# A change to a kernel

A Trainium2 kernel in Tile. Each change is traced through the code before it is run; then its result is given, and at the end why.

## The inputs

From the reference program:

~~~python
D_MODEL = 1024
BATCH = 1
SEQ = 1024
DEPTH = 1
N_META = 16
LEAD = 128
PAD = LEAD - N_META
EPS = 1e-6
GLA_HEADS = 4
GLA_DK = D_MODEL // 2
GLA_DV = D_MODEL
GLA_HK = GLA_DK // GLA_HEADS
GLA_HV = GLA_DV // GLA_HEADS
GLA_RANK = 16
GLA_NORMALIZER = 16.0
GLA_CHUNK = 64
SWA_HQ = 16
SWA_HKV = 2
SWA_HD = 64
SWA_GRP = SWA_HQ // SWA_HKV
SWA_WINDOW = 128
SWA_BLOCK = 128
SSD_DINNER = 2 * D_MODEL
SSD_HEADDIM = 64
SSD_HEADS = SSD_DINNER // SSD_HEADDIM
SSD_GROUPS = 4
SSD_HPG = SSD_HEADS // SSD_GROUPS
SSD_DSTATE = 128
SSD_CONV = 4
SSD_CHUNK = 128
SSD_XBC = SSD_DINNER + 2 * SSD_GROUPS * SSD_DSTATE
N_BRANCH = 3
D_FF = 4 * D_MODEL
IN_SIZES = (GLA_DK, GLA_DK, GLA_DV, GLA_DV, GLA_RANK,
            SWA_HQ * SWA_HD, SWA_HKV * SWA_HD, SWA_HKV * SWA_HD,
            SSD_DINNER, SSD_XBC, SSD_HEADS,
            N_BRANCH * D_MODEL)
N_IN = sum(IN_SIZES)
kernel_name = "hybrid_gla_swa_ssd_gated_merge"
_first_inputs = setup_inputs
~~~

The reference program's inputs, by name, type and shape:

~~~text
x: float32 [1, 1024, 1024]
meta_tokens: float32 [16, 1024]
norm_mix: float32 [1, 1024]
w_in: float32 [1, 1024, 12592]
b_gate: float32 [1, 3072]
gla_w_gate_up: float32 [1, 16, 512]
gla_b_gate_up: float32 [1, 512]
gla_norm: float32 [1, 256]
swa_sinks: float32 [1, 16]
ssd_conv_w: float32 [1, 4, 3072]
ssd_conv_b: float32 [1, 3072]
ssd_dt_bias: float32 [1, 32]
ssd_A_log: float32 [1, 32]
ssd_D: float32 [1, 32]
ssd_norm: float32 [1, 2048]
w_branch_gla: float32 [1, 1024, 1024]
w_branch_swa: float32 [1, 1024, 1024]
w_branch_ssd: float32 [1, 2048, 1024]
w_out: float32 [1, 1024, 1024]
norm_mlp: float32 [1, 1024]
w_mlp_in: float32 [1, 1024, 4096]
w_mlp_out: float32 [1, 4096, 1024]
final_norm: float32 [1024]
~~~

## The kernel

This version passes the check below. Parts that the changes do not touch are left out, as marked.

~~~python
from contextlib import ExitStack
import concourse.bass as bass
import concourse.tile as tile
from concourse import mybir
from concourse.masks import make_identity
from concourse._compat import with_exitstack
F32 = mybir.dt.float32
F32R = mybir.dt.float32r
U32 = mybir.dt.uint32
AF = mybir.ActivationFunctionType
ALU = mybir.AluOpType
PSUM = bass.MemoryType.PSUM
DRAM = bass.MemoryType.DRAM
P = 128
D = 1024
KD = D // P
SEQ = 1024
NM = 16
T = NM + SEQ
NT = SEQ // P
EPS = 1e-6
GQ, GK, GV, GR, GLR = 0, 512, 1024, 2048, 3072
SQ, SK, SV = 3088, 4112, 4240
MZ, MX, MDT, GATE = 4368, 6416, 9488, 9520
MB, MC = MX + 2048, MX + 2560
PIECES = ((0, 346), (346, 346), (692, 348))
CONV_PIECES = ((0, 346), (342, 350), (688, 352))
HALVES = ((NM, 512), (NM + 512, 512))
NEG = -1e38
ZA = 2
FG, FS, FE = (1, 1, 1, 0), (1, 1, 1, 0), (2, 1, 1, 1)
HP = 600
def up(ap, axis, shape):
    return ap.unsqueeze(axis).broadcast_to(shape)
@with_exitstack
def hybrid_layer_kernel(ctx, tc, x, meta_tokens, norm_mix, w_in, b_gate, gla_w_gate_up, gla_b_gate_up,
# ... lines 37 to 40 left out
    sub, add, mult, amax, amin = ALU.subtract, ALU.add, ALU.mult, ALU.max, ALU.min
# ... lines 42 to 45 left out
    const = ctx.enter_context(tc.tile_pool(name="const", bufs=1))
    wp = ctx.enter_context(tc.tile_pool(name="wp", bufs=2))
    dram = ctx.enter_context(tc.tile_pool(name="dram", bufs=1, space=DRAM))
    p1 = ctx.enter_context(ExitStack())
    acc = p1.enter_context(tc.tile_pool(name="acc", bufs=2, space=PSUM))
    sm = ctx.enter_context(tc.tile_pool(name="sm", bufs=4))
    def acc_tile():
        return acc.tile([P, 512], F32, tag="acc", name="acc_ps")
    def bank(pool, tag, bufs):
        return pool.tile([P, 512], F32, tag=tag, name=f"ps_{tag}", bufs=bufs)
    def bank_pool(name):
        return tc.tile_pool(name=name, bufs=1, space=PSUM, reuse_waits="tile")
    ident = const.tile([P, P], F32, name="ident")
    make_identity(nc, ident)
    mhalf = const.tile([P, 8], F32, name="mhalf")
    nc.gpsimd.memset(mhalf, -0.5)
    causal = const.tile([P, P], F32, name="causal")
# ... lines 63 to 66 left out
    def rstd_of(ss, n, name, rows=P, cols=1):
        ms = sm.tile([P, 8], F32, tag="ms", name="ms")
        nc.vector.tensor_scalar(ms[:rows, :cols], ss, 1.0 / n, EPS, op0=mult, op1=add)
        rs = sm.tile([P, 8], F32, tag="rs", name=name)
        nc.gpsimd.tensor_tensor(rs[:rows, :cols], ms[:rows, :cols], mhalf[:rows, :cols], ALU.pow)
        return rs[:rows, :cols]
    vec_src = ((norm_mix, 8), (norm_mlp, 8), (gla_norm, 2), (ssd_norm, 16), (b_gate, 24),
               (gla_b_gate_up, 4), (ssd_conv_b, 24))
    NV = sum(n for _, n in vec_src)
    vecs = const.tile([P, NV], F32, name="vecs")
    cw = const.tile([P, 4, 24], F32, name="cw")
    with tc.tile_pool(name="ld", bufs=1) as ld, bank_pool("bld") as bk:
        rows = ld.tile([P, P], F32, name="vrows")
        r0 = 0
        for src, n in vec_src:
            nc.scalar.dma_start(rows[r0:r0 + n, :], src[0].rearrange("(k p) -> k p", p=P))
            r0 += n
        ps = bank(bk, "a", 2)
        nc.tensor.transpose(out=ps[:, :NV], in_=rows[:NV, :], identity=ident[:NV, :NV])
        nc.vector.tensor_copy(vecs, ps[:, :NV])
        rows2 = ld.tile([P, P], F32, name="vrows2")
        nc.scalar.dma_start(rows2[:96, :], ssd_conv_w[0].rearrange("j (k p) -> (j k) p", p=P))
        ps = bank(bk, "a", 2)
# ... lines 90 to 93 left out
    for nm, (_, n) in zip(("nmix", "nmlp", "ngla", "nssd", "bgate", "bgk", "cb"), vec_src):
        offs[nm] = r0
        r0 += n
    def vec(nm, i):
        return vecs[:, offs[nm] + i:offs[nm] + i + 1]
    ogla = [dram.tile([2, P, SEQ], F32R, name=f"ogla{i}") for i in range(8)]
    oswa = dram.tile([2, D, SEQ], F32R, name="oswa")
    ossd = [dram.tile([2, P, SEQ], F32R, name=f"ossd{i}") for i in range(16)]
    gated = [dram.tile([P, SEQ], F32, name=f"gate{i}") for i in range(24)]
    zd = [dram.tile([SEQ, 512], F32, name=f"zd{i}") for i in range(4)]
    acs_d = dram.tile([32, SEQ], F32, name="acs_d")
    dec_d = dram.tile([32, NT], F32, name="dec_d")
    def w_split(loads, cols):
        raw = wp.tile([P, 2048], F32, tag="raw", name="w_raw")
        loads(raw)
        hi = wp.tile([P, 2048], F32R, tag="whi", name="w_hi")
        lo = wp.tile([P, 2048], F32R, tag="wlo", name="w_lo")
        nc.scalar.copy(hi[:, :cols], raw[:, :cols])
        nc.vector.tensor_tensor(lo[:, :cols], raw[:, :cols], hi[:, :cols].bitcast(F32), sub)
        return hi, lo
    def w_cols(view, ranges):
        tot = sum(n for _, n in ranges)
        def loads(raw):
            rv = raw[:, :KD * tot].rearrange("p (k c) -> p k c", k=KD)
            o = 0
            for c, n in ranges:
                nc.sync.dma_start(rv[:, :, o:o + n], view[:, :, c:c + n])
                o += n
        hi, lo = w_split(loads, KD * tot)
        return (hi[:, :KD * tot].rearrange("p (k c) -> p k c", k=KD),
                lo[:, :KD * tot].rearrange("p (k c) -> p k c", k=KD))
    def mm3(ps, pairs):
        n = len(pairs)
        for i, (lh, ll, rh, rl) in enumerate(pairs):
            nc.tensor.matmul(ps, lhsT=lh, rhs=rh, start=(i == 0), stop=False)
            nc.tensor.matmul(ps, lhsT=lh, rhs=rl, start=False, stop=False)
            nc.tensor.matmul(ps, lhsT=ll, rhs=rh, start=False, stop=(i == n - 1))
    def evac_split(hi, lo, ps, scale):
        nc.scalar.activation(hi, ps, AF.Copy, scale=scale)
        nc.vector.scalar_tensor_tensor(out=lo, in0=ps, scalar=scale, in1=hi.bitcast(F32), op0=mult, op1=sub)
    with p1:
        hp = p1.enter_context(tc.tile_pool(name="hp", bufs=1, side="right"))
        fp = p1.enter_context(tc.tile_pool(name="fp", bufs=2, side="right"))
        hh = [hp.tile([P, T], F32R, name=f"hh{k}") for k in range(KD)]
        hl = [hp.tile([P, T], F32R, name=f"hl{k}") for k in range(KD)]
        def fm(w, off, width, pieces, evac):
            whi, wlo = w
            for c0, n in pieces:
                ps = acc_tile()
                mm3(ps[:width, :n], [(whi[:, k, off:off + width], wlo[:, k, off:off + width],
                                      hh[k][:, c0:c0 + n], hl[k][:, c0:c0 + n]) for k in range(KD)])
                evac(ps[:width, :n], c0, n)
        def tm(w, off, width, c0, n):
            whi, wlo = w
            ps = acc_tile()
            o = ps[:n, :width]
            for k in range(KD):
                h_h, h_l = hh[k][:, c0:c0 + n], hl[k][:, c0:c0 + n]
                nc.tensor.matmul(o, lhsT=h_h, rhs=whi[:, k, off:off + width], start=(k == 0), stop=False)
                nc.tensor.matmul(o, lhsT=h_h, rhs=wlo[:, k, off:off + width], start=False, stop=False)
                nc.tensor.matmul(o, lhsT=h_l, rhs=whi[:, k, off:off + width], start=False, stop=(k == KD - 1))
            return o
        def zgen(g):
            for i in range(2):
                w = w_cols(w_in_v, ((MZ + g * 512 + i * 256, 256),))
                for t in range(NT):
                    st = fp.tile([P, 256], F32, tag="zs", name="zst")
                    nc.scalar.activation(st, tm(w, 0, 256, NM + t * P, P), AF.Silu)
                    nc.sync.dma_start(zd[g][t * P:(t + 1) * P, i * 256:(i + 1) * 256], st)
                    yield
        def ggen():
            for i in range(12):
                w = w_cols(w_in_v, ((GATE + i * 256, 256),))
                for j in range(2):
                    for piece in HALVES:
                        def ev(ps, c0, n, ct=2 * i + j):
                            st = fp.tile([P, 512], F32, tag="gs", name="gst")
                            nc.scalar.activation(st, ps, AF.Identity, bias=vec("bgate", ct))
                            nc.sync.dma_start(gated[ct][:, c0 - NM:c0 - NM + n], st)
                        fm(w, j * P, P, (piece,), ev)
                yield
        zfillers = [zgen(g) for g in range(4)]
        gfiller = ggen()
        def run(it, n):
            for _ in range(n):
                if next(it, 0) == 0:
                    return
        def zfill(n, g=0):
            run(zfillers[g], n)
        def fill(n):
            run(gfiller, n)
        with tc.tile_pool(name="n1", bufs=4) as n1, bank_pool("bn1") as bk:
            def norm_rows(src, rows, nm):
                xt = n1.tile([P, D], F32, tag="xt", name="xt")
                nc.sync.dma_start(xt[:rows], src)
                h = n1.tile([P, D], F32, tag="h", name="h", bufs=6)
                ss = sm.tile([P, 1], F32, tag="ss", name="ss")
                nc.scalar.activation(h[:rows], xt[:rows], AF.Square, accum_out=ss[:rows])
                rs = rstd_of(ss[:rows], D, "rs1", rows)
                nc.vector.tensor_scalar(h[:rows], xt[:rows], rs, None, op0=mult)
                return h
            def half(b):
                hs = [norm_rows(x2d[t * P:(t + 1) * P, :], P, t) for t in range(4 * b, 4 * b + 4)]
                c0, n = HALVES[b]
                for k in range(KD):
                    ps = bank(bk, "a", 6)
                    for t in range(4):
                        nc.tensor.transpose(out=ps[:, t * P:(t + 1) * P], in_=hs[t][:, k * P:(k + 1) * P],
                                            identity=ident)
                    evac_split(hh[k][:, c0:c0 + n], hl[k][:, c0:c0 + n], ps, vec("nmix", k))
# ... lines 204 to 206 left out
            for k in range(KD):
                ps = bank(bk, "a", 6)
                nc.tensor.transpose(out=ps[:, :NM], in_=hm[:NM, k * P:(k + 1) * P], identity=ident[:NM, :NM])
                evac_split(hh[k][:, :NM], hl[k][:, :NM], ps[:, :NM], vec("nmix", k))
            half(1)
            zfill(ZA)
        def gla():
            gc = es.enter_context(tc.tile_pool(name="gc", bufs=1, reuse_waits="tile"))
            gp = es.enter_context(tc.tile_pool(name="gp", bufs=1, reuse_waits="tile"))
            bk = es.enter_context(bank_pool("bgla"))
            wup = gc.tile([16, 512], F32, name="wup")
            nc.scalar.dma_start(wup, gla_w_gate_up[0])
            reset = gc.tile([P, T], F32, name="reset")
# ... lines 220 to 223 left out
            for i in range(3):
                a = gc.tile([P, P], F32, name=f"at{i}")
                nc.gpsimd.memset(a, 0.0)
                ats.append(a)
            for h in range(4):
                z = gp.tile([P, T], F32, tag="z", name="z")
                az = gp.tile([P, T], F32, tag="az", name="az")
# ... lines 231 to 239 left out
                G = gp.tile([P, T], F32, tag="G", name="G")
# ... lines 241 to 247 left out
                eg = gp.tile([P, SEQ], F32, tag="az", name="eg")
                nc.scalar.activation(eg, G[:, NM:], AF.Exp, scale=s16)
                kst = gp.tile([P, 8, 2, 64], F32, tag="kst", name="kst")
                kx = gp.tile([P, 8, 2, 64], F32, tag="kx", name="kx")
                ka = gp.tile([P, 8, 64], F32, tag="ka", name="ka")
                km = gp.tile([P, NM], F32, tag="km", name="km")
# ... lines 254 to 263 left out
                dab = gp.tile([P, 8], F32, tag="dab", name="dab")
# ... lines 265 to 267 left out
                vm = gp.tile([NM, 256], F32, tag="vm", name="vm")
                nc.scalar.copy(vm, tm(wv, 0, 256, 0, NM))
                for t in range(NT):
                    vtt = gp.tile([P, 256], F32, tag="vt", name="vt", bufs=8)
# ... lines 272 to 275 left out
                for t in range(NT):
                    rtt = gp.tile([P, 256], F32, tag="rt", name="rt", bufs=8)
# ... lines 278 to 280 left out
                kT = gp.tile([P, T], F32, tag="z", name="kT")
                def ek(ps, c0, n):
                    nc.scalar.copy(kT[:, c0:c0 + n], ps)
# ... lines 284 to 289 left out
                qd = gp.tile([P, SEQ], F32, tag="qd", name="qd")
                def eq(ps, c0, n):
                    nc.vector.scalar_tensor_tensor(out=qd[:, c0 - NM:c0 - NM + n], in0=ps, scalar=float(P) ** -0.5,
                                                   in1=eg[:, c0 - NM:c0 - NM + n], op0=mult, op1=mult)
                fm(wqk, P, P, HALVES, eq)
                qdr = qd.rearrange("p (a b t) -> p a b t", b=2, t=64)
                qx = gp.tile([P, 8, 2, 64], F32, tag="qx", name="qx")
                nc.gpsimd.tensor_copy(qx[:, :, 0, :], qdr[:, :, 0, :])
                nc.vector.tensor_tensor(qx[:, :, 1, :], qdr[:, :, 1, :], up(egr[:, :, 0, 63], 2, s8), mult)
                ktm = gp.tile([P, 8, P], F32, tag="ktm", name="ktm")
                for b in range(2):
                    ps = bank(bk, "tr", 2)
# ... lines 302 to 305 left out
                kmt = gp.tile([NM, P], F32, tag="kmt", name="kmt")
                ps = bank(bk, "tr", 2)
                nc.tensor.transpose(out=ps[:NM, :P], in_=km, identity=ident)
                nc.scalar.copy(kmt, ps[:NM, :P])
                fill(FG[h])
# ... lines 311 to 314 left out
                S = gp.tile([P, 256], F32, tag="S", name="S", bufs=2)
                nc.vector.tensor_copy(S, ps[:, :256])
                ogs = []
                for p in range(8):
# ... lines 319 to 331 left out
                    if p < 7:
                        psS = bank(bk, "S", 1)
                        nc.tensor.matmul(psS[:, :256], lhsT=ktm[:, p, :], rhs=vt[p], start=True, stop=True)
                        S2 = gp.tile([P, 256], F32, tag="S", name="S", bufs=2)
                        nc.vector.scalar_tensor_tensor(out=S2, in0=S, scalar=dab[:, p:p + 1], in1=psS[:, :256],
                                                       op0=mult, op1=add)
                        S = S2
                    og = gp.tile([P, 256], F32, tag="og", name="og", bufs=5)
                    ss = sm.tile([P, 1], F32, tag="ss", name="gss")
# ... lines 341 to 344 left out
                    if p % 4 == 3:
                        for c in range(2):
                            ps = bank(bk, "tr", 2)
# ... lines 348 to 350 left out
                            st = gp.tile([P, 2, 512], F32R, tag="st", name="gst", bufs=2)
# ... lines 352 to 355 left out
        def swa():
            sc = es.enter_context(tc.tile_pool(name="sc", bufs=1, reuse_waits="tile"))
            sp = es.enter_context(tc.tile_pool(name="sp", bufs=2, reuse_waits="tile"))
            bk = es.enter_context(bank_pool("bswa"))
            sinks = sc.tile([P, 16], F32, name="sinks")
            nc.scalar.dma_start(sinks, swa_sinks[0].partition_broadcast(P))
            m1 = sc.tile([P, 256], F32, name="m1")
            m0 = sc.tile([P, 144], F32, name="m0")
            nc.gpsimd.memset(m1, 0.0)
            nc.gpsimd.memset(m0, 0.0)
            def sel(ap, n, base, cm, step):
                nc.gpsimd.affine_select(out=ap, in_=ap, pattern=[[step, n]], compare_op=ALU.is_ge, fill=NEG,
                                        base=base, channel_multiplier=cm)
# ... lines 369 to 373 left out
            kT = sp.tile([P, T], F32, tag="pe", name="skT")
            vT = sp.tile([P, T], F32, tag="pe", name="svT")
# ... lines 376 to 378 left out
            for s in range(2):
                src, oth = slice(64 * s, 64 * s + 64), slice(64 - 64 * s, 128 - 64 * s)
                kh = sc.tile([P, T], F32R, name=f"kh{s}")
                kl = sc.tile([P, T], F32R, name=f"kl{s}")
# ... lines 383 to 387 left out
            vv = [sc.tile([P, NT, P], F32R, name=f"vv{s}") for s in range(2)]
            vvm = [sc.tile([NM, P], F32R, name=f"vvm{s}") for s in range(2)]
            def vsplit(dst, ps, s):
                nc.scalar.copy(dst[..., 0:64], ps[..., 64 * s:64 * s + 64])
                nc.vector.tensor_tensor(dst[..., 64:128], ps[..., 64 * s:64 * s + 64], dst[..., 0:64].bitcast(F32), sub)
# ... lines 393 to 404 left out
            for s in range(2):
                kh, kl = kk[s]
                for jg in range(2):
                    h0 = 8 * s + 4 * jg
                    w = w_cols(w_in_v, ((SQ + h0 * 64, 256),))
                    qq = [sp.tile([P, SEQ], F32R, tag="qq", name="qq", bufs=6) for _ in range(4)]
                    for j in range(2):
                        def ev(ps, c0, n, j=j):
                            c = slice(c0 - NM, c0 - NM + n)
                            q0, q1 = qq[2 * j][:, c], qq[2 * j + 1][:, c]
                            nc.scalar.activation(q0[0:64], ps[0:64], AF.Copy, scale=0.125)
                            nc.scalar.activation(q1[64:128], ps[64:128], AF.Copy, scale=0.125)
                            nc.vector.scalar_tensor_tensor(out=q0[64:128], in0=ps[0:64], scalar=0.125,
                                                           in1=q0[0:64].bitcast(F32), op0=mult, op1=sub)
                            nc.vector.scalar_tensor_tensor(out=q1[0:64], in0=ps[64:128], scalar=0.125,
                                                           in1=q1[64:128].bitcast(F32), op0=mult, op1=sub)
# ... lines 421 to 425 left out
        def swa_block(sp, bk, sinks, m0, m1, kh, kl, vv, vvm, qq, h0, b):
# ... lines 427 to 431 left out
            pe = sp.tile([P, 4, 256], F32, tag="pe", name="pe")
            mxs = sp.tile([P, 4], F32, tag="mxs", name="mxs")
            zs = sp.tile([P, 4], F32, tag="zs", name="zs")
# ... lines 435 to 445 left out
            es_ = sp.tile([P, 4], F32, tag="es", name="es")
# ... lines 447 to 453 left out
            nc.vector.reciprocal(zs, zs)
            nc.gpsimd.tensor_tensor(pe[:, :, :nk], pe[:, :, :nk], up(zs, 2, [P, 4, nk]), mult)
            pso = bank(bk, "o", 2)
            for ip, (k0, n, v) in enumerate(parts):
# ... lines 458 to 460 left out
                pT = sp.tile([P, 2, 512], F32R, tag="pT", name="pT", bufs=3)
# ... lines 462 to 466 left out
            t = sp.tile([64, 512], F32, tag="ot", name="ot")
            nc.scalar.copy(t, pso[64:128])
            nc.vector.tensor_tensor(t, pso[0:64], t, add)
            st = sp.tile([64, 2, 512], F32R, tag="st", name="sst", bufs=1)
# ... lines 471 to 476 left out
        def ssd(g):
            CH = 512
            zfill(1000, g)
            BF = ep.tile([P, T], F32, tag="BF", name="BF")
            CF = ep.tile([P, T], F32, tag="CF", name="CF")
            BT = ep.tile([P, NT + 1, P], F32, tag="BT", name="BT")
            xT = ep.tile([P, NT + 1, CH], F32, tag="xT", name="xT")
            def conv(w, off, ct, dst):
                def ev(ps, c0, n):
                    lead = 4 if c0 else 0
                    d0, m = c0 + lead, n - lead
                    nc.scalar.activation(dst[:, d0:d0 + m], ps[:, lead:], AF.Identity, scale=cw[:, 3, ct:ct + 1],
                                         bias=vec("cb", ct))
                    for j in range(2, -1, -1):
                        sh = 3 - j
                        o = 0 if lead else sh
                        d = dst[:, d0 + o:d0 + m]
                        nc.vector.scalar_tensor_tensor(out=d, in0=ps[:, lead + o - sh:n - sh], scalar=cw[:, j, ct:ct + 1],
                                                       in1=d, op0=mult, op1=add)
                    nc.scalar.activation(dst[:, d0:d0 + m], dst[:, d0:d0 + m], AF.Silu)
                fm(w, off, P, CONV_PIECES, ev)
            def to_tm(src, dst, c0):
                ps = bank(bk, "tr", 2)
                nc.tensor.transpose(out=ps[:NM, :P], in_=src[:, 0:NM], identity=ident)
                nc.vector.tensor_copy(dst[:NM, NT, c0:c0 + P], ps[:NM, :P])
                for b in range(2):
                    ps = bank(bk, "tr", 2)
                    for i in range(4):
                        t = 4 * b + i
                        nc.tensor.transpose(out=ps[:, i * P:(i + 1) * P], in_=src[:, NM + t * P:NM + (t + 1) * P],
                                            identity=ident)
                    nc.scalar.copy(dst[:, 4 * b:4 * b + 4, c0:c0 + P], ps.rearrange("p (a t) -> p a t", a=4))
            for i in range(2):
                w = w_cols(w_in_v, ((MX + g * CH + i * 256, 256),))
                for j in range(2):
                    xF = ep.tile([P, T], F32, tag="xF", name="xF", bufs=3)
                    conv(w, j * P, 4 * g + 2 * i + j, xF)
                    to_tm(xF, xT, (2 * i + j) * P)
            w = w_cols(w_in_v, ((MB + g * P, P), (MC + g * P, P)))
# ... lines 516 to 518 left out
            s3 = [P, 8, 64]
            def r3(ap):
                return ap.rearrange("p (h c) -> p h c", h=8)
            def tcol(t, a, rows=P):
                return up(tms[:rows, t, a * 32 + 8 * g:a * 32 + 8 * g + 8], 2, [rows, 8, 64])
            xe = ep.tile([P, CH], F32, tag="xe", name="xe", bufs=2)
            nc.vector.tensor_tensor(r3(xe[:NM]), r3(xT[:NM, NT, :]), tcol(NT, 3, NM), mult)
            ps = bank(bk, "y", 3)
            nc.tensor.matmul(ps, lhsT=BT[:NM, NT, :], rhs=xe[:NM], start=True, stop=True)
            S = ep.tile([P, CH], F32, tag="S", name="S", bufs=2)
            nc.vector.tensor_copy(S, ps)
            yns = []
            fill(FE[g])
            hpr = tc.high_priority(offset=HP)
            hpr.__enter__()
            for c in range(NT):
                cs = slice(NM + c * P, NM + (c + 1) * P)
                ab = ep.tile([P, 8, P], F32, tag="ab", name="ab", bufs=2)
                nc.gpsimd.dma_start(ab, acs_d[8 * g:8 * g + 8, c * P:(c + 1) * P].partition_broadcast(P))
                zt = ep.tile([P, CH], F32, tag="zt", name="zt", bufs=2)
                nc.gpsimd.dma_start(zt, zd[g][c * P:(c + 1) * P, :])
                psC = bank(bk, "cb", 1)
                nc.tensor.matmul(psC[:, :P], lhsT=BF[:, cs], rhs=CF[:, cs], start=True, stop=True)
                cb = ep.tile([P, P], F32, tag="cb", name="cb", bufs=2)
                nc.vector.tensor_tensor(cb, psC[:, :P], causal, mult)
                for h in range(8):
                    nc.vector.tensor_scalar(ab[:, h, :], ab[:, h, :], tms[:, c, 32 + 8 * g + h:32 + 8 * g + h + 1], 0.0,
                                            op0=sub, op1=amin)
                nc.scalar.activation(ab, ab, AF.Exp)
                nc.vector.tensor_tensor(ab, ab, up(cb, 1, [P, 8, P]), mult)
                xd = ep.tile([P, CH], F32, tag="xd", name="xd", bufs=2)
                nc.vector.tensor_tensor(r3(xd), r3(xT[:, c, :]), tcol(c, 0), mult)
                psD = bank(bk, "y", 3)
                for h in range(8):
                    nc.tensor.matmul(psD[:, h * 64:(h + 1) * 64], lhsT=ab[:, h, :], rhs=xd[:, h * 64:(h + 1) * 64],
                                     start=True, stop=True)
                psY = bank(bk, "y", 3)
                nc.tensor.matmul(psY, lhsT=CF[:, cs], rhs=S, start=True, stop=True)
                y = ep.tile([P, CH], F32, tag="y", name="y", bufs=2)
                nc.gpsimd.tensor_tensor(r3(y), r3(xT[:, c, :]), up(db[:, 8 * g:8 * g + 8], 2, s3), mult)
                t2 = ep.tile([P, CH], F32, tag="t2", name="t2", bufs=1)
                nc.vector.tensor_tensor(r3(t2), r3(psY), tcol(c, 2), mult)
                nc.vector.tensor_tensor(y, y, psD, add)
                nc.vector.tensor_tensor(y, y, t2, add)
                if c < NT - 1:
                    xe = ep.tile([P, CH], F32, tag="xe", name="xe", bufs=2)
                    nc.gpsimd.tensor_tensor(r3(xe), r3(xT[:, c, :]), tcol(c, 3), mult)
                    psS = bank(bk, "y", 3)
                    nc.tensor.matmul(psS, lhsT=BT[:, c, :], rhs=xe, start=True, stop=True)
                    S2 = ep.tile([P, CH], F32, tag="S", name="S", bufs=2)
                    nc.gpsimd.tensor_tensor(r3(S2), r3(S), up(decb[:, 8 * g:8 * g + 8, c], 2, s3), mult)
                    nc.vector.tensor_tensor(S2, S2, psS, add)
                    S = S2
                nc.vector.tensor_tensor(y, y, zt, mult)
                ss = sm.tile([P, 1], F32, tag="ss", name="yss")
                nc.scalar.activation(zt, y, AF.Square, accum_out=ss)
                rs = rstd_of(ss, CH, "yrs")
                yn = ep.tile([P, CH], F32, tag="yn", name="yn", bufs=2)
                nc.scalar.activation(yn, y, AF.Copy, scale=rs)
                yns.append(yn)
                if c % 2 == 1:
                    for i in range(4):
                        ps = bank(bk, "tr", 2)
                        for u in range(2):
                            nc.tensor.transpose(out=ps[:, u * P:(u + 1) * P],
                                                in_=yns[c - 1 + u][:, i * P:(i + 1) * P], identity=ident)
                        st = ep.tile([P, 2, 256], F32R, tag="st", name="yst", bufs=1)
                        evac_split(st[:, 0, :], st[:, 1, :], ps[:, :256], vec("nssd", 4 * g + i))
                        nc.sync.dma_start(ossd[4 * g + i].bitcast(F32).rearrange("s p t -> p s t")[:, :, (c - 1) * P:(c + 1) * P],
                                          st.bitcast(F32))
            hpr.__exit__(None, None, None)
        es = ExitStack()
        lrT = es.enter_context(tc.tile_pool(name="gl", bufs=1)).tile([16, T], F32, name="lrT")
        tms = hp.tile([P, NT + 1, P], F32, name="tms")
        with tc.tile_pool(name="dtp", bufs=1, reuse_waits="tile") as dp, bank_pool("bdt") as bk:
            def loads(raw):
                rv = raw[:, :KD * 64].rearrange("p (k c) -> p k c", k=KD)
                nc.gpsimd.memset(rv[:, :, 16:32], 0.0)
                nc.sync.dma_start(rv[:, :, 0:16], w_in_v[:, :, GLR:GLR + 16])
                nc.sync.dma_start(rv[:, :, 32:64], w_in_v[:, :, MDT:MDT + 32])
            hi, lo = w_split(loads, KD * 64)
            w = (hi[:, :KD * 64].rearrange("p (k c) -> p k c", k=KD), lo[:, :KD * 64].rearrange("p (k c) -> p k c", k=KD))
            dtb = dp.tile([64, 1], F32, name="dtb")
            nc.scalar.dma_start(dtb[32:64, :], ssd_dt_bias[0].unsqueeze(1))
            an = dp.tile([64, 1], F32, name="an")
# ... lines 604 to 607 left out
            e = dp.tile([64, T], F32, name="dte")
            dt = dp.tile([64, T], F32, name="dt")
            def ev(ps, c0, n):
                nc.scalar.copy(lrT[:, c0:c0 + n], ps[0:16])
                nc.scalar.activation(e[r, c0:c0 + n], ps[r], AF.Abs, bias=dtb[r])
                nc.vector.tensor_scalar(dt[r, c0:c0 + n], ps[r], dtb[r], 0.0, op0=add, op1=amax)
            fm(w, 0, 64, PIECES, ev)
            wv_ = dp.tile([64, T], F32, name="dtw")
            ln = dp.tile([64, T], F32, name="dtl")
# ... lines 617 to 625 left out
            stk = dp.tile([P, T], F32, name="stk")
            nc.vector.tensor_scalar(ln[r], dt[r], an[r], None, op0=mult)
            rst = dp.tile([64, T], F32, name="rst")
# ... lines 629 to 648 left out
        decb = hp.tile([P, 32, NT], F32, name="decb")
        nc.sync.dma_start(decb, dec_d.partition_broadcast(P))
        db = hp.tile([P, 32], F32, name="db")
# ... lines 652 to 656 left out
        with tc.tile_pool(name="ep", bufs=1, reuse_waits="tile") as ep, bank_pool("bssd") as bk:
# ... lines 658 to 660 left out
    with ExitStack() as p2:
        op = p2.enter_context(tc.tile_pool(name="op", bufs=24, reuse_waits="tile"))
        mp = p2.enter_context(tc.tile_pool(name="mp", bufs=8, reuse_waits="tile"))
        tp = p2.enter_context(tc.tile_pool(name="tp", bufs=2, reuse_waits="tile"))
        pp = p2.enter_context(tc.tile_pool(name="pp", bufs=8, space=PSUM, reuse_waits="tile"))
        def ps_tile():
            return pp.tile([P, 512], F32, tag="pp", name="pp_ps")
        def hl_tile():
            return op.tile([P, 2, 512], F32R, tag="o", name="o")
        merged = [mp.tile([P, SEQ], F32, tag="m", name=f"mg{i}") for i in range(8)]
        def mm6(ps, w, j, xs, k, n):
            for t, st, sp_ in ((0, True, False), (1, False, True)):
                lh = w[t][:, k, j * P:(j + 1) * P]
                for b in range(2):
                    nc.tensor.matmul(ps[b], lhsT=lh, rhs=xs[b][:, 0, :], start=(st and k == 0),
                                     stop=(sp_ and k == n - 1))
                    if t == 0:
                        nc.tensor.matmul(ps[b], lhsT=lh, rhs=xs[b][:, 1, :], start=False, stop=False)
        def branch(src, br, wv, first):
            o = []
            for k in range(KD):
                row = []
                for b in range(2):
                    t = hl_tile()
                    nc.gpsimd.dma_start(t, src[k].rearrange("s p t -> p s t")[:, :, b * 512:(b + 1) * 512])
                    row.append(t)
                o.append(row)
            for i in range(4):
                w = w_cols(wv, ((i * 256, 256),))
                pss = [[ps_tile() for _ in range(2)] for _ in range(2)]
                for k in range(KD):
                    for j in range(2):
                        mm6(pss[j], w, j, o[k], k, KD)
                for j in range(2):
                    ct = 2 * i + j
                    for b in range(2):
                        g = tp.tile([P, 512], F32, tag="g", name="g", bufs=4)
                        nc.sync.dma_start(g, gated[8 * br + ct][:, b * 512:(b + 1) * 512])
                        nc.scalar.activation(g, g, AF.Sigmoid)
                        m = merged[ct][:, b * 512:(b + 1) * 512]
                        if first:
                            nc.vector.tensor_tensor(m, pss[j][b], g, mult)
                        else:
                            nc.vector.tensor_tensor(g, pss[j][b], g, mult)
                            nc.gpsimd.tensor_tensor(m, m, g, add)
        def kview(w):
            return w.rearrange("(k p) c -> p k c", p=P)
        branch(ogla, 0, kview(w_branch_gla[0]), True)
        branch([oswa[:, k * P:(k + 1) * P, :] for k in range(KD)], 1, kview(w_branch_swa[0]), False)
        branch(ossd[0:8], 2, kview(w_branch_ssd[0][0:D]), False)
        branch(ossd[8:16], 2, kview(w_branch_ssd[0][D:2 * D]), False)
# ... lines 712 to 720 left out
        for t in range(NT):
            xt = mp.tile([P, D], F32, tag="m", name=f"x2_{t}")
            nc.sync.dma_start(xt, x2d[t * P:(t + 1) * P, :])
            x2.append(xt)
        fnb = tp.tile([P, D], F32, name="fnb", bufs=1)
        nc.sync.dma_start(fnb, final_norm.partition_broadcast(P))
        def tm2(ps, lhs, rhs):
            n = len(lhs)
            for i in range(n):
                x, (rh, rl) = lhs[i], rhs[i]
                nc.tensor.matmul(ps, lhsT=x[:, 0], rhs=rh, start=(i == 0), stop=False)
                nc.tensor.matmul(ps, lhsT=x[:, 0], rhs=rl, start=False, stop=False)
                nc.tensor.matmul(ps, lhsT=x[:, 1], rhs=rh, start=False, stop=(i == n - 1))
# ... lines 734 to 743 left out
        def row_rstd(t, sq):
            ss = sm.tile([P, 1], F32, tag="ss", name="ss2")
            nc.scalar.activation(sq, x2[t], AF.Square, accum_out=ss)
            return rstd_of(ss, D, "rs2")
        h2 = []
        for b in range(2):
            hs = []
            for t in range(4 * b, 4 * b + 4):
                h = tp.tile([P, D], F32, tag="h2", name="h2", bufs=4)
# ... lines 753 to 763 left out
        NB = 16
        for blk in range(NB):
            w = w_cols(wmi_v, ((blk * 256, 256),))
            hid = []
            for j in range(2):
                for b in range(2):
# ... lines 770 to 772 left out
                    rl = tp.tile([P, 512], F32, tag="g", name="rl", bufs=4)
# ... lines 774 to 778 left out
                    hid.append(t)
            def loads(raw, blk=blk):
                nc.sync.dma_start(raw.rearrange("p (k c) -> p k c", k=2), kview(w_mlp_out[0][blk * 256:(blk + 1) * 256, :]))
            wo = w_split(loads, 2048)
            for t in range(NT):
# ... lines 784 to 791 left out
                if blk == NB - 1:
                    y = tp.tile([P, D], F32, tag="h2", name="yout", bufs=4)
# ... lines 794 to 796 left out
_INS = ['x', 'meta_tokens', 'norm_mix', 'w_in', 'b_gate', 'gla_w_gate_up', 'gla_b_gate_up', 'gla_norm',
# ... lines 798 to 800 left out
_OUTS = [((1, 1024, 1024), 'float32')]
def kernel(**inputs):
# ... lines 803 to 809 left out
    for name in _INS:
        a = _np.ascontiguousarray(inputs[name])
        arrays[f"in_{name}_dram"] = a
        args.append(nc.dram_tensor(f"in_{name}_dram", a.shape, _mybir.dt.from_np(a.dtype), kind="ExternalInput").ap())
    for i, (shape, dtype) in enumerate(_OUTS):
        dt = _mybir.dt.from_np(_np.dtype(dtype))
        args.append(nc.dram_tensor(f"out_{i}_dram", shape, dt, kind="ExternalOutput").ap())
# ... lines 817 to 822 left out
~~~

## The check

Each version is built for the chip and then run in the instruction-level simulator with its race detector on. The run must end, and the outputs must be finite and agree with the reference within bounds. A version can fail by a data race, a semaphore race, a deadlock, NaN or inf, wrong values, a read of memory that it has not written, or a refusal by the build. The simulator fills memory that was never written with NaN and refuses most reads of bytes that still belong to an earlier tile. Tile gives a tile its slot at its first write; tiles of one tag take their slots in the order in which the code first writes them, while other ready work may be reordered; a deadlock over slots is found when the kernel is built. The race detector takes semaphore waits and drains, with what follows from them, as order. Queue order serves between TensorE's matmuls and transposes, except in the row-tile case below; on another engine it does not order a compute instruction's write after an earlier compute instruction's read, whatever the distance. It also counts as data races, when nothing orders them, two engines on one PSUM bank and 32-partition quadrant, reads included; two matmuls from different row tiles of one tiling mode into one bank and quadrant; and two Pool instructions in which different Q7 cores both read or both write the same 16 partitions, the cores being counted from each operand's start partition. A wait on an engine's compute instruction covers its earlier compute instructions. Most reads of SBUF or PSUM bytes last written under another tensor's name are refused, padding included.

## Change 1, to the kernel above

~~~diff
--- before.py
+++ after.py
@@ -28,7 +28,7 @@
 HALVES = ((NM, 512), (NM + 512, 512))
 NEG = -1e38
 ZA = 2
-FG, FS, FE = (1, 1, 1, 0), (1, 1, 1, 0), (2, 1, 1, 1)
+FG, FS, FE = (1, 1, 1, 0), (1, 0, 1, 1), (1, 1, 1, 1)
 HP = 600
 def up(ap, axis, shape):
     return ap.unsqueeze(axis).broadcast_to(shape)
@@ -47,7 +47,7 @@
     wp = ctx.enter_context(tc.tile_pool(name="wp", bufs=2))
     dram = ctx.enter_context(tc.tile_pool(name="dram", bufs=1, space=DRAM))
     p1 = ctx.enter_context(ExitStack())
-    acc = p1.enter_context(tc.tile_pool(name="acc", bufs=2, space=PSUM))
+    acc = p1.enter_context(tc.tile_pool(name="acc", bufs=3, space=PSUM))
     sm = ctx.enter_context(tc.tile_pool(name="sm", bufs=4))
     def acc_tile():
         return acc.tile([P, 512], F32, tag="acc", name="acc_ps")
@@ -98,20 +98,30 @@
         return vecs[:, offs[nm] + i:offs[nm] + i + 1]
     ogla = [dram.tile([2, P, SEQ], F32R, name=f"ogla{i}") for i in range(8)]
     oswa = dram.tile([2, D, SEQ], F32R, name="oswa")
-    ossd = [dram.tile([2, P, SEQ], F32R, name=f"ossd{i}") for i in range(16)]
+    ossd = [dram.tile([2, 512, SEQ], F32R, name=f"ossd{g}") for g in range(4)]
     gated = [dram.tile([P, SEQ], F32, name=f"gate{i}") for i in range(24)]
     zd = [dram.tile([SEQ, 512], F32, name=f"zd{i}") for i in range(4)]
     acs_d = dram.tile([32, SEQ], F32, name="acs_d")
     dec_d = dram.tile([32, NT], F32, name="dec_d")
-    def w_split(loads, cols):
+    def w_split(loads, cols, scales=None):
         raw = wp.tile([P, 2048], F32, tag="raw", name="w_raw")
         loads(raw)
         hi = wp.tile([P, 2048], F32R, tag="whi", name="w_hi")
         lo = wp.tile([P, 2048], F32R, tag="wlo", name="w_lo")
-        nc.scalar.copy(hi[:, :cols], raw[:, :cols])
-        nc.vector.tensor_tensor(lo[:, :cols], raw[:, :cols], hi[:, :cols].bitcast(F32), sub)
+        if scales is not None:
+            n = cols // len(scales)
+            for i, sc in enumerate(scales):
+                c = slice(i * n, (i + 1) * n)
+                nc.scalar.activation(hi[:, c], raw[:, c], AF.Copy, scale=sc)
+                nc.vector.scalar_tensor_tensor(out=lo[:, c], in0=raw[:, c], scalar=sc, in1=hi[:, c].bitcast(F32),
+                                               op0=mult, op1=sub)
+            return hi, lo
+        h = cols // 2
+        for c in (slice(0, h), slice(h, cols)):
+            nc.scalar.copy(hi[:, c], raw[:, c])
+            nc.vector.tensor_tensor(lo[:, c], raw[:, c], hi[:, c].bitcast(F32), sub)
         return hi, lo
-    def w_cols(view, ranges):
+    def w_cols(view, ranges, scales=None):
         tot = sum(n for _, n in ranges)
         def loads(raw):
             rv = raw[:, :KD * tot].rearrange("p (k c) -> p k c", k=KD)
@@ -119,7 +129,7 @@
             for c, n in ranges:
                 nc.sync.dma_start(rv[:, :, o:o + n], view[:, :, c:c + n])
                 o += n
-        hi, lo = w_split(loads, KD * tot)
+        hi, lo = w_split(loads, KD * tot, scales)
         return (hi[:, :KD * tot].rearrange("p (k c) -> p k c", k=KD),
                 lo[:, :KD * tot].rearrange("p (k c) -> p k c", k=KD))
     def mm3(ps, pairs):
@@ -196,7 +206,7 @@
                 hs = [norm_rows(x2d[t * P:(t + 1) * P, :], P, t) for t in range(4 * b, 4 * b + 4)]
                 c0, n = HALVES[b]
                 for k in range(KD):
-                    ps = bank(bk, "a", 6)
+                    ps = bank(bk, "a", 5)
                     for t in range(4):
                         nc.tensor.transpose(out=ps[:, t * P:(t + 1) * P], in_=hs[t][:, k * P:(k + 1) * P],
                                             identity=ident)
@@ -205,7 +215,7 @@
             half(0)
             zfill(4)
             for k in range(KD):
-                ps = bank(bk, "a", 6)
+                ps = bank(bk, "a", 5)
                 nc.tensor.transpose(out=ps[:, :NM], in_=hm[:NM, k * P:(k + 1) * P], identity=ident[:NM, :NM])
                 evac_split(hh[k][:, :NM], hl[k][:, :NM], ps[:, :NM], vec("nmix", k))
             half(1)
@@ -298,13 +308,13 @@
                 nc.vector.tensor_tensor(qx[:, :, 1, :], qdr[:, :, 1, :], up(egr[:, :, 0, 63], 2, s8), mult)
                 ktm = gp.tile([P, 8, P], F32, tag="ktm", name="ktm")
                 for b in range(2):
-                    ps = bank(bk, "tr", 2)
+                    ps = bank(bk, "tr", 1)
                     for i in range(4):
                         nc.tensor.transpose(out=ps[:, i * P:(i + 1) * P],
                                             in_=kst[:, 4 * b + i].rearrange("p b t -> p (b t)"), identity=ident)
                     nc.scalar.copy(ktm[:, 4 * b:4 * b + 4, :].rearrange("p a t -> p (a t)"), ps)
                 kmt = gp.tile([NM, P], F32, tag="kmt", name="kmt")
-                ps = bank(bk, "tr", 2)
+                ps = bank(bk, "tr", 1)
                 nc.tensor.transpose(out=ps[:NM, :P], in_=km, identity=ident)
                 nc.scalar.copy(kmt, ps[:NM, :P])
                 fill(FG[h])
@@ -344,7 +354,7 @@
                     ogs.append(og)
                     if p % 4 == 3:
                         for c in range(2):
-                            ps = bank(bk, "tr", 2)
+                            ps = bank(bk, "tr", 1)
                             for i in range(4):
                                 nc.tensor.transpose(out=ps[:, i * P:(i + 1) * P],
                                                     in_=ogs[p - 3 + i][:, c * P:(c + 1) * P], identity=ident)
@@ -453,7 +463,7 @@
             nc.vector.tensor_tensor(zs, zs, es_, add)
             nc.vector.reciprocal(zs, zs)
             nc.gpsimd.tensor_tensor(pe[:, :, :nk], pe[:, :, :nk], up(zs, 2, [P, 4, nk]), mult)
-            pso = bank(bk, "o", 2)
+            pso = bank(bk, "o", 1)
             for ip, (k0, n, v) in enumerate(parts):
                 pst = bank(bk, "tr", 2)
                 for j in range(4):
@@ -509,7 +519,7 @@
             for i in range(2):
                 w = w_cols(w_in_v, ((MX + g * CH + i * 256, 256),))
                 for j in range(2):
-                    xF = ep.tile([P, T], F32, tag="xF", name="xF", bufs=3)
+                    xF = ep.tile([P, T], F32, tag="xF", name="xF", bufs=2)
                     conv(w, j * P, 4 * g + 2 * i + j, xF)
                     to_tm(xF, xT, (2 * i + j) * P)
             w = w_cols(w_in_v, ((MB + g * P, P), (MC + g * P, P)))
@@ -521,72 +531,69 @@
                 return ap.rearrange("p (h c) -> p h c", h=8)
             def tcol(t, a, rows=P):
                 return up(tms[:rows, t, a * 32 + 8 * g:a * 32 + 8 * g + 8], 2, [rows, 8, 64])
+            cb = ep.tile([P, NT, P], F32, tag="cb", name="cb")
+            for b in range(2):
+                ps = bank(bk, "tr", 2)
+                for i in range(4):
+                    cs = slice(NM + (4 * b + i) * P, NM + (4 * b + i + 1) * P)
+                    nc.tensor.matmul(ps[:, i * P:(i + 1) * P], lhsT=BF[:, cs], rhs=CF[:, cs], start=True, stop=True)
+                nc.vector.tensor_tensor(cb[:, 4 * b:4 * b + 4, :], ps.rearrange("p (a t) -> p a t", a=4),
+                                        up(causal, 1, [P, 4, P]), mult)
             xe = ep.tile([P, CH], F32, tag="xe", name="xe", bufs=2)
             nc.vector.tensor_tensor(r3(xe[:NM]), r3(xT[:NM, NT, :]), tcol(NT, 3, NM), mult)
             ps = bank(bk, "y", 3)
             nc.tensor.matmul(ps, lhsT=BT[:NM, NT, :], rhs=xe[:NM], start=True, stop=True)
             S = ep.tile([P, CH], F32, tag="S", name="S", bufs=2)
             nc.vector.tensor_copy(S, ps)
-            yns = []
             fill(FE[g])
-            hpr = tc.high_priority(offset=HP)
-            hpr.__enter__()
-            for c in range(NT):
-                cs = slice(NM + c * P, NM + (c + 1) * P)
-                ab = ep.tile([P, 8, P], F32, tag="ab", name="ab", bufs=2)
-                nc.gpsimd.dma_start(ab, acs_d[8 * g:8 * g + 8, c * P:(c + 1) * P].partition_broadcast(P))
-                zt = ep.tile([P, CH], F32, tag="zt", name="zt", bufs=2)
-                nc.gpsimd.dma_start(zt, zd[g][c * P:(c + 1) * P, :])
-                psC = bank(bk, "cb", 1)
-                nc.tensor.matmul(psC[:, :P], lhsT=BF[:, cs], rhs=CF[:, cs], start=True, stop=True)
-                cb = ep.tile([P, P], F32, tag="cb", name="cb", bufs=2)
-                nc.vector.tensor_tensor(cb, psC[:, :P], causal, mult)
-                for h in range(8):
-                    nc.vector.tensor_scalar(ab[:, h, :], ab[:, h, :], tms[:, c, 32 + 8 * g + h:32 + 8 * g + h + 1], 0.0,
-                                            op0=sub, op1=amin)
-                nc.scalar.activation(ab, ab, AF.Exp)
-                nc.vector.tensor_tensor(ab, ab, up(cb, 1, [P, 8, P]), mult)
-                xd = ep.tile([P, CH], F32, tag="xd", name="xd", bufs=2)
-                nc.vector.tensor_tensor(r3(xd), r3(xT[:, c, :]), tcol(c, 0), mult)
-                psD = bank(bk, "y", 3)
-                for h in range(8):
-                    nc.tensor.matmul(psD[:, h * 64:(h + 1) * 64], lhsT=ab[:, h, :], rhs=xd[:, h * 64:(h + 1) * 64],
-                                     start=True, stop=True)
-                psY = bank(bk, "y", 3)
-                nc.tensor.matmul(psY, lhsT=CF[:, cs], rhs=S, start=True, stop=True)
-                y = ep.tile([P, CH], F32, tag="y", name="y", bufs=2)
-                nc.gpsimd.tensor_tensor(r3(y), r3(xT[:, c, :]), up(db[:, 8 * g:8 * g + 8], 2, s3), mult)
-                t2 = ep.tile([P, CH], F32, tag="t2", name="t2", bufs=1)
-                nc.vector.tensor_tensor(r3(t2), r3(psY), tcol(c, 2), mult)
-                nc.vector.tensor_tensor(y, y, psD, add)
-                nc.vector.tensor_tensor(y, y, t2, add)
-                if c < NT - 1:
-                    xe = ep.tile([P, CH], F32, tag="xe", name="xe", bufs=2)
-                    nc.gpsimd.tensor_tensor(r3(xe), r3(xT[:, c, :]), tcol(c, 3), mult)
-                    psS = bank(bk, "y", 3)
-                    nc.tensor.matmul(psS, lhsT=BT[:, c, :], rhs=xe, start=True, stop=True)
-                    S2 = ep.tile([P, CH], F32, tag="S", name="S", bufs=2)
-                    nc.gpsimd.tensor_tensor(r3(S2), r3(S), up(decb[:, 8 * g:8 * g + 8, c], 2, s3), mult)
-                    nc.vector.tensor_tensor(S2, S2, psS, add)
-                    S = S2
-                nc.vector.tensor_tensor(y, y, zt, mult)
-                ss = sm.tile([P, 1], F32, tag="ss", name="yss")
-                nc.scalar.activation(zt, y, AF.Square, accum_out=ss)
-                rs = rstd_of(ss, CH, "yrs")
-                yn = ep.tile([P, CH], F32, tag="yn", name="yn", bufs=2)
-                nc.scalar.activation(yn, y, AF.Copy, scale=rs)
-                yns.append(yn)
-                if c % 2 == 1:
+            with tc.high_priority(offset=HP):
+                for c in range(NT):
+                    cs = slice(NM + c * P, NM + (c + 1) * P)
+                    ab = ep.tile([P, 8, P], F32, tag="ab", name="ab", bufs=2)
+                    nc.sync.dma_start(ab, acs_d[8 * g:8 * g + 8, c * P:(c + 1) * P].partition_broadcast(P))
+                    zt = ep.tile([P, CH], F32, tag="zt", name="zt", bufs=2)
+                    nc.sync.dma_start(zt, zd[g][c * P:(c + 1) * P, :])
+                    nc.gpsimd.tensor_tensor(ab, ab, up(tms[:, c, 32 + 8 * g:40 + 8 * g], 2, [P, 8, P]), sub)
+                    nc.scalar.activation(ab, ab, AF.Exp)
+                    nc.vector.scalar_tensor_tensor(out=ab, in0=ab, scalar=1.0, in1=up(cb[:, c, :], 1, [P, 8, P]),
+                                                   op0=amin, op1=mult)
+                    xd = ep.tile([P, CH], F32, tag="xd", name="xd", bufs=2)
+                    nc.vector.tensor_tensor(r3(xd), r3(xT[:, c, :]), tcol(c, 0), mult)
+                    psD = bank(bk, "y", 3)
+                    for h in range(8):
+                        nc.tensor.matmul(psD[:, h * 64:(h + 1) * 64], lhsT=ab[:, h, :], rhs=xd[:, h * 64:(h + 1) * 64],
+                                         start=True, stop=True)
+                    psY = bank(bk, "y", 3)
+                    nc.tensor.matmul(psY, lhsT=CF[:, cs], rhs=S, start=True, stop=True)
+                    y = ep.tile([P, CH], F32, tag="y", name="y", bufs=2)
+                    nc.gpsimd.tensor_tensor(r3(y), r3(xT[:, c, :]), up(db[:, 8 * g:8 * g + 8], 2, s3), mult)
+                    t2 = ep.tile([P, CH], F32, tag="t2", name="t2", bufs=1)
+                    nc.vector.tensor_tensor(r3(t2), r3(psY), tcol(c, 2), mult)
+                    nc.vector.tensor_tensor(y, y, psD, add)
+                    nc.vector.tensor_tensor(y, y, t2, add)
+                    if c < NT - 1:
+                        xe = ep.tile([P, CH], F32, tag="xe", name="xe", bufs=2)
+                        nc.gpsimd.tensor_tensor(r3(xe), r3(xT[:, c, :]), tcol(c, 3), mult)
+                        psS = bank(bk, "y", 3)
+                        nc.tensor.matmul(psS, lhsT=BT[:, c, :], rhs=xe, start=True, stop=True)
+                        S2 = ep.tile([P, CH], F32, tag="S", name="S", bufs=2)
+                        nc.gpsimd.tensor_tensor(r3(S2), r3(S), up(decb[:, 8 * g:8 * g + 8, c], 2, s3), mult)
+                        nc.vector.tensor_tensor(S2, S2, psS, add)
+                        S = S2
+                    nc.vector.tensor_tensor(y, y, zt, mult)
+                    ss = sm.tile([P, 1], F32, tag="ss", name="yss")
+                    nc.scalar.activation(zt, y, AF.Square, accum_out=ss)
+                    rs = rstd_of(ss, CH, "yrs")
+                    nc.scalar.activation(y, y, AF.Copy, scale=rs)
+                    ps = bank(bk, "tr", 2)
                     for i in range(4):
-                        ps = bank(bk, "tr", 2)
-                        for u in range(2):
-                            nc.tensor.transpose(out=ps[:, u * P:(u + 1) * P],
-                                                in_=yns[c - 1 + u][:, i * P:(i + 1) * P], identity=ident)
-                        st = ep.tile([P, 2, 256], F32R, tag="st", name="yst", bufs=1)
-                        evac_split(st[:, 0, :], st[:, 1, :], ps[:, :256], vec("nssd", 4 * g + i))
-                        nc.sync.dma_start(ossd[4 * g + i].bitcast(F32).rearrange("s p t -> p s t")[:, :, (c - 1) * P:(c + 1) * P],
-                                          st.bitcast(F32))
-            hpr.__exit__(None, None, None)
+                        nc.tensor.transpose(out=ps[:, i * P:(i + 1) * P], in_=y[:, i * P:(i + 1) * P], identity=ident)
+                    st = ep.tile([P, 2, CH], F32R, tag="st", name="yst", bufs=2)
+                    nc.scalar.copy(st[:, 0, :], ps)
+                    nc.vector.tensor_tensor(st[:, 1, :], ps, st[:, 0, :].bitcast(F32), sub)
+                    for u in range(2):
+                        nc.sync.dma_start(ossd[g].bitcast(F32)[u].rearrange("(i p) t -> p i t", p=P)[:, :, c * P:(c + 1) * P],
+                                          st[:, u, :].bitcast(F32).rearrange("p (i t) -> p i t", i=4))
         es = ExitStack()
         lrT = es.enter_context(tc.tile_pool(name="gl", bufs=1)).tile([16, T], F32, name="lrT")
         tms = hp.tile([P, NT + 1, P], F32, name="tms")
@@ -676,7 +683,7 @@
                                      stop=(sp_ and k == n - 1))
                     if t == 0:
                         nc.tensor.matmul(ps[b], lhsT=lh, rhs=xs[b][:, 1, :], start=False, stop=False)
-        def branch(src, br, wv, first):
+        def branch(src, br, wv, first, scales=None):
             o = []
             for k in range(KD):
                 row = []
@@ -686,7 +693,7 @@
                     row.append(t)
                 o.append(row)
             for i in range(4):
-                w = w_cols(wv, ((i * 256, 256),))
+                w = w_cols(wv, ((i * 256, 256),), scales)
                 pss = [[ps_tile() for _ in range(2)] for _ in range(2)]
                 for k in range(KD):
                     for j in range(2):
@@ -707,8 +714,9 @@
             return w.rearrange("(k p) c -> p k c", p=P)
         branch(ogla, 0, kview(w_branch_gla[0]), True)
         branch([oswa[:, k * P:(k + 1) * P, :] for k in range(KD)], 1, kview(w_branch_swa[0]), False)
-        branch(ossd[0:8], 2, kview(w_branch_ssd[0][0:D]), False)
-        branch(ossd[8:16], 2, kview(w_branch_ssd[0][D:2 * D]), False)
+        for q in range(2):
+            branch([ossd[2 * q + k // 4][:, (k % 4) * P:(k % 4 + 1) * P, :] for k in range(KD)], 2,
+                   kview(w_branch_ssd[0][q * D:(q + 1) * D]), False, [vec("nssd", 8 * q + k) for k in range(KD)])
         mh = []
         for b in range(2):
             for k in range(KD):
~~~

### Trace

1. The diff, in order.
   - `FS`, `FE`: filler counts only.
   - `acc`: 2 to 3 PSUM banks.
   - `ossd`: sixteen `[2, P, SEQ]` tiles become four `[2, 512, SEQ]`.
   - `w_split`, `w_cols`: optional per-k `scales`; the plain split runs in two halves.
   - Tag "a" 6 to 5, gla "tr" 2 to 1, swa "o" 2 to 1, `xF` 3 to 2 slots.
   - `ssd`: `cb` for all chunks is computed first through "tr". The "cb" bank and the `yn` tiles go. The clamp moves behind `Exp`. `ab` and `zt` loads move to sync. `st` becomes `[P, 2, 512]`, two slots, without `nssd`.
   - `branch`: takes `scales`; the ssd calls re-index.

2. Do the PSUM banks still fit in eight? In the norm phase, `acc` 3 plus "a" 5 make 8. In ssd the old sum was 2 + "tr" 2 + "cb" 1 + "y" 3 = 8; the new one is 3 + 2 + 3 = 8. In gla and swa, one bank leaves a tag as one joins `acc`, so the sum is unchanged. bdt's bank counts lie in lines left out. Phase two uses `pp` with 8 after p1 has closed. The printed sums fit.

3. Can a one-slot tag block itself? In gla, each "tr" bank gets its transposes, then a read that needs no second "tr" bank. With c = 0 then 1, the second waits for the first one's evacuation. In swa, `pso` collects over `parts`, then `nc.scalar.copy(t, pso[64:128])` and the following add release it before the next block writes. No wait leads back to itself.

4. Is there SBUF room? In ep, `xF` gives back 4160 and `yn` 4096; `cb` grows from 1024 to 4096, and `st` from 2048 to 8192. Net: +960, so the total in bytes matters.
   - ep: BF and CF 8320, BT 4608, xT 18432, xF 8320, xe 4096, S 4096, cb 4096, ab 8192, zt 4096, xd 4096, y 4096, t2 2048, st 8192; sum 82688.
   - wp: 3 × 2 × 8192 = 49152.
   - hp: 16 × 4160 + tms 4608 + decb 1024 + db 128 = 72320.
   - fp: 2048 + 4096 = 6144.
   - const: about 1792; sm: about 384 if padded.

   The total is about 212480. The Trainium skill's SBUF page leaves about 208 KiB after the descriptor scratch, so only a few hundred bytes remain. This assumes that `es`, holding `lrT`, is closed before ep, and that no hidden const tile exists; those lines are left out. Tight, but the printed tiles fit.

5. Is `cb` right? For b = 0, i = 0..3 covers chunks 0..3 in 128-column strips of one bank, each a single `start=True, stop=True` product. A later `start` clears only written bits, not data, as the Trainium skill's PSUM page says; nothing accumulates afterwards. b = 1 covers chunks 4..7. The mask multiplies all four strips by `causal` through a step-0 axis, with one PSUM input. `cb[:, c, :]` for c = 7 lies in the second write. All eight chunks are written before the loop reads them.

6. Does the unclamped `Exp` damage anything? `ab` is now acs[t] minus acs[s]. For t before s this is positive, and may exceed 88 if the decay is strong, giving +inf. The next line applies `op0=amin` with 1.0, so inf becomes 1, and `op1=mult` meets a `cb` entry masked to zero. Entries with t at or after s are at most 1 apart from rounding, as formerly. No inf times zero arises, because the minimum comes first. A transient inf in `ab` remains conceivable, depending on the data; the check speaks of outputs being finite.

7. Are the new operands legal? The Pool subtract reads `ab` and `tms` columns 32+8g to 40+8g, all SBUF, shape `[P, 8, P]`; these are the columns that the old per-head scalar used. The `ab` loads from sync fill 128 partitions, below the descriptor limit: 8 rows of 512 bytes per partition. No cast occurs, so HWDGE serves. `ab` is read by Pool, then ScalarE, then VectorE in place; each step is a tracked dependency. This closes without conflict.

8. The tail per chunk: `zt` is overwritten by Square after the `mult` has read it. `y` is scaled in place once `rs` exists. Four transposes read y into four strips of one "tr" bank. `st[:, 0, :]` is the rounded copy, and the residue subtracts it. At c = 0 and 1 the two `st` slots fill; c = 2 must wait for the c = 0 stores, a release on two DMAs. The full 512 columns of both halves are written before the stores. Between ScalarE and VectorE reading the bank, the residue needs the copy's result, so they cannot overlap.

9. Does the store match the reader? `rearrange("(i p) t -> p i t")` puts strip i on rows 128i..128i+127 of `ossd[g]`, columns c·128 onward, for u = 0 and 1. The reader for q = 0, k = 5 takes `ossd[1]` rows 128..255, channel 640, which equals k·128. For q = 1, k = 7: `ossd[3]` rows 384..511, channel 1920. Eight chunks cover 1024 columns, so every byte read has been written under the same tile.

10. Does `nssd` move correctly? A per-channel factor on the contraction may sit on the weight rows. With cols 2048 and eight scales n = 256, so slice i is exactly k = i of the `(k c)` layout. `vec("nssd", 8 * q + k)` is a `[P, 1]` column for channel 1024q + 128k + p. hi is the rounded product and lo its remainder. Values agree with the former scaling up to rounding.

11. Plain halves: cols 512 gives 256 + 256, 2048 gives 1024 + 1024; both cover the range.

12. Are all gates still produced? If FG and FS are used once per entry, the printed fills drop from 11 to 10 of 12 generator steps. The earlier count was also short of 12, so a hidden line must run the rest; whether it drains everything lies in lines left out.

13. Weighing: no certain fault emerges. The riskiest new access is the post-`Exp` clamp, closed by `op0=amin` preceding the multiply by the masked `cb`. Then come the narrow SBUF margin and the hidden gate drain. The forecast is a pass, with a residue for space and a transient inf.

Verdict before the run: it passes the check (chance of passing: 80 in 100).

### Result

The version produced NaN or inf.

~~~text
NonfiniteError: dt.float32@ab_8647_set:[[1024, 128], [1, 1024]]_acted has 15578 nonfinite elements, 11.88507080078125%
~~~

## Trying a fix

Step 6 found it: `nc.scalar.activation(ab, ab, AF.Exp)` overflows before `op0=amin` runs. The message names `ab`, 128 by 1024 elements, with 15578 nonfinite, 11.885 percent of 131072. The simulator refuses such a write itself, so a repair must cap the exponent at zero before `Exp`, as formerly.

~~~diff
--- before.py
+++ after.py
@@ -555,4 +555,5 @@
                     nc.sync.dma_start(zt, zd[g][c * P:(c + 1) * P, :])
                     nc.gpsimd.tensor_tensor(ab, ab, up(tms[:, c, 32 + 8 * g:40 + 8 * g], 2, [P, 8, P]), sub)
+                    nc.vector.tensor_scalar(ab, ab, 0.0, None, op0=amin)
                     nc.scalar.activation(ab, ab, AF.Exp)
                     nc.vector.scalar_tensor_tensor(out=ab, in0=ab, scalar=1.0, in1=up(cb[:, c, :], 1, [P, 8, P]),
~~~

With every exponent at most zero, `Exp` gives values from 0 to 1, so the later minimum with 1.0 changes nothing and masked `cb` entries still give zero. The added VectorE instruction works in place on the same tile, takes no slot and no bank, and waits for the Pool subtract. The remaining risk is a second fault hidden by the early stop, in the output tail or the moved `nssd` scales; both read as correct. Chance of passing: 90 in 100.

The patched version passed the check.

The run confirms the cure: with the exponent capped at zero before `Exp`, the check passes, so neither the output tail nor the moved `nssd` scales hid a second fault that the check sees. "Step 6 found it" credits too much: step 6 saw the inf and called it harmless. The try's "must cap the exponent at zero" is too strict: any cap below the overflow limit would keep `Exp` finite, and the later minimum would still bring the value down to 1; zero is the former bound. With the cap at zero, the later `op0=amin` with 1.0 only repeats a bound. The patched version was not run on a chip.

## Why change 1 failed

The rule that decides the case is the check's own: NaN or inf fails a version where a ScalarE activation such as this `Exp` writes it, in an intermediate tile as well as in an output. A later instruction that would remove it comes too late.

Before the change, `op1=amin` with 0.0 in the per-head `tensor_scalar` protected these lines, since it bounded each exponent before `Exp` read it.

On a chip the failing version's result is likely harmless: +inf would meet `amin` with 1.0 before the masked multiply. That rests on VectorE's minimum of +inf and 1.0 being 1.0 (not run).

The trace in hindsight. Step 6 went wrong. It saw the positive difference, the limit of 88 and the inf, then closed on "No inf times zero arises, because the minimum comes first" and read the check as "the check speaks of outputs being finite". The check's list of failures says "NaN or inf" without limiting it to outputs. The old line's `op1=amin` with 0.0 stood before `Exp`, a printed sign that the masked half may have positive differences; its removal deserved to be followed to the first non-finite write, not to the output. Step 13 repeated the error when it called the post-`Exp` clamp "closed by `op0=amin` preceding the multiply by the masked `cb`", and it left the transient inf as a mere residue.

Step 9's mapping holds. Step 4's narrow margin was no fault: the build got as far as a run, and the patched version, which adds no tile, passed.

To carry over. When a clamp is moved from before an exponential to after it, compute the largest argument over the masked entries too, since this check refuses inf in the intermediate tile even if a later minimum would remove it.
